# A change to a kernel

A Trainium2 kernel in raw Bass. Each change is traced through the code before it is run; then its result is given, and at the end why.

## The inputs

From the reference program:

~~~python
D_MODEL = 1024
BATCH = 1
SEQ = 512
DEPTH = 2
N_MIXERS = 2
N_A = (DEPTH + 1) // 2
N_B = DEPTH // 2
SSM_EXPAND = 2
D_INNER = SSM_EXPAND * D_MODEL
SSM_HEAD_DIM = 64
SSM_HEADS = D_INNER // SSM_HEAD_DIM
SSM_GROUPS = 8
SSM_HPG = SSM_HEADS // SSM_GROUPS
SSM_STATE = 128
CONV_K = 4
CONV_DIM = D_INNER + 2 * SSM_GROUPS * SSM_STATE
SSM_IN_DIM = D_INNER + CONV_DIM + SSM_HEADS
NORM_GROUP = D_INNER // SSM_GROUPS
CHUNK = 128
DT_MIN = 0.001
DT_MAX = 0.1
MLA_HEADS = 16
Q_LORA = 384
KV_LORA = 256
QK_NOPE = 64
QK_ROPE = 32
V_DIM = 64
QK_DIM = QK_NOPE + QK_ROPE
MLA_IN_DIM = Q_LORA + KV_LORA + QK_ROPE
ROPE_THETA = 10000.0
Q_BLOCK = 128
D_FF = 2816
EPS = 1e-6
DEPTH_2 = 1
HEAD_DIM = 64
BLOCK = 128
SWA_Q_HEADS = 8
SWA_KV_HEADS = 2
SWA_GROUP = SWA_Q_HEADS // SWA_KV_HEADS
WINDOW = 128
SWA_WIDTH = SWA_Q_HEADS * HEAD_DIM
KV_WIDTH = SWA_KV_HEADS * HEAD_DIM
LRU_WIDTH = D_MODEL // 4
LRU_BLOCKS = 8
LRU_BLOCK_W = LRU_WIDTH // LRU_BLOCKS
CONV_WIDTH = 4
LRU_C = 8.0
def setup_inputs(seed=0):
    out = dict(first_inputs(seed))
    for name, value in second_inputs(seed + 1).items():
        if name != "x":
            out[name + "_2"] = value
    return out
def setup_inputs(seed=0):
    import zlib
    import numpy as np
    out = dict(_drawn_inputs(seed))
    spreads = {}
    factors = {'mla_q_a_norm': 5.921,
     'mla_kv_a_norm': 3.462,
     'mla_q_norm': 5.507,
     'mla_k_norm': 5.454,
     'lru_ba_2': 64.0,
     'lru_bx_2': 50.66,
     'b_router_group_2': 18.292,
     'b_router_expert_2': 53.933,
     'norm_ffn_2': 2.84,
     'sinks_2': 3.836,
     'conv_b_2': 5.262}
    for name, (base, spread) in spreads.items():
        noise = np.random.default_rng([zlib.crc32(name.encode()), seed]).standard_normal(out[name].shape)
        drawn = base * np.exp(spread * noise) if base else spread * noise
        out[name] = jnp.asarray(drawn.astype(out[name].dtype))
    for name, factor in factors.items():
        out[name] = (out[name] * factor).astype(out[name].dtype)
    return out
~~~

## The kernel

This version passes the check below. Parts that the changes do not touch are left out, as marked.

~~~python
import concourse.bass as bass
import concourse.mybir as mybir
from concourse.alu_op_type import AluOpType as ALU
F32 = mybir.dt.float32
F32R = mybir.dt.float32r
I32 = mybir.dt.int32
ACT = mybir.ActivationFunctionType
AX = mybir.AxisListType.X
P = 128
T = 512
NT = T // P
D = 1024
# ... lines 13 to 18 left out
GROUPS, HG, HEAD_P, STATE = 8, 4, 64, 128
CONV_DIM = D_INNER + 2 * GROUPS * STATE
CONV_TILES = CONV_DIM // P
CONV_K = 4
SSM_HEADS = GROUPS * HG
MLA_HEADS, Q_LORA, KV_LORA, NOPE, ROPE, V_DIM = 16, 384, 256, 64, 32, 64
QK = NOPE + ROPE
HR = ROPE // 2
LQ, LK = Q_LORA // P, KV_LORA // P
# ... lines 28 to 38 left out
SLOTS = 4
UNIT = 8 * P
# ... lines 41 to 43 left out
def span(n):
    return slice(n * P, (n + 1) * P)
# ... lines 46 to 72 left out
        self.te, self.ve, self.ae, self.ge, self.se = nc.tensor, nc.vector, nc.scalar, nc.gpsimd, nc.sync
        self.base = (nc.sbuf_base + 63) // 64 * 64
# ... lines 75 to 82 left out
    def up(self, name, key, by=1):
        sem = self.sem(name)
        name, full = SHARED.get(name, name), name
        self.counts[name] += by
        self.seen[full, key] = self.counts[name]
        return sem, by
    def at(self, name, key):
        sem = self.sem(name)
        if self.values:
            return sem, self.values[name, key]
        return sem, 1
    def last(self, name):
        return self.sem(name), self.counts[SHARED.get(name, name)]
    def sb(self, name, shape, dt=F32):
        size = 4
        for n in shape[1:]:
            size *= n
        if size >= 1024:
            self.base = (self.base + 63) // 64 * 64
        self.n_names += 1
        t = self.nc.alloc_sbuf_tensor_at(f"{name}_{self.n_names}", list(shape), dt, offset=self.base)
        self.base += (size + 31) // 32 * 32
        assert self.base <= self.nc.sbuf_usable_end, (name, self.base)
        return t
    def sb_both(self, name, shape):
        at = self.base
        rounded = self.sb(name, shape, F32R)
        self.base = at
# ... lines 111 to 117 left out
    k.unit_at[stage] = len(k.units)
    k.units += units
def columns(w, c, width=P, at=0):
    return w[:, c:c + width], 0, P, at
def plan(k):
    d = k.d
    k.unit_at = {}
# ... lines 125 to 127 left out
        for half in range(2):
# ... lines 129 to 148 left out
    mla = [([columns(m_in, (LQ + LK) * P, ROPE), columns(m_in, 0, P - ROPE, ROPE)], KD, 1)]
# ... lines 150 to 167 left out
def load_unit(k, u):
    se = k.se
    if u >= SLOTS:
        se.wait_ge(*k.at("unit", u - SLOTS))
    for ap, start, stride, c in k.units[u][0]:
        n, width = ap.shape[0] // P, ap.shape[1]
# ... lines 174 to 176 left out
    ge = k.ge
# ... lines 178 to 181 left out
    ae = k.ae
# ... lines 183 to 189 left out
    te = k.te
    x_hi, x_lo = x
    hi, lo = k.w_hi[:, u % SLOTS, span(b)], k.w_lo[:, u % SLOTS, span(b)]
# ... lines 193 to 195 left out
def matmul_unit(k, u, banks, rhs, start=True, stop=True):
    te = k.te
    _, kt, mt = k.units[u]
# ... lines 199 to 204 left out
    te = k.te
# ... lines 206 to 220 left out
def gain(k, stage, m):
    return k.col("norm_w", NORM_AT[stage] * KD + m)
def norm_tensor(k, stage):
    te = k.te
# ... lines 225 to 233 left out
    ae = k.ae
# ... lines 235 to 241 left out
    ve = k.ve
# ... lines 243 to 254 left out
    ae = k.ae
# ... lines 256 to 265 left out
def residual_vector(k, tag, m, bank, gate, following=None, rows=None):
    ve = k.ve
# ... lines 268 to 276 left out
    ve = k.ve
# ... lines 278 to 285 left out
    ae = k.ae
# ... lines 287 to 292 left out
def tables(k):
# ... lines 294 to 320 left out
def setup_tiles(k):
    sb = k.sb
    k.bank = [k.nc.alloc_psum_tensor(f"bank{b}", [P, T], F32) for b in range(8)]
# ... lines 324 to 328 left out
    k.ring_at = k.base
# ... lines 330 to 332 left out
    k.nr = sb("norm_r", [P, T])
# ... lines 334 to 351 left out
    k.acs_rows = k.nc.dram_tensor("acs_rows", [SSM_HEADS, T], F32).ap()
# ... lines 353 to 356 left out
    k.table = sb("table", [P, 3, P])
    k.masks = sb("masks", [P, 5 * P])
    k.base = k.stage_at
def setup_pool(k):
    ge = k.ge
# ... lines 362 to 369 left out
    ge.affine_select(out=k.ident[:, :], in_=k.ident[:, :], compare_op=ALU.not_equal, fill=1.0, base=0, pattern=[[-1, P]],
                     channel_multiplier=1).then_inc(*k.up("const", "ident"))
    ge.affine_select(out=k.causal01[:, :], in_=k.causal01[:, :], compare_op=ALU.is_ge, fill=0.0, base=0, pattern=[[1, P]],
                     channel_multiplier=-1).then_inc(*k.up("const", "causal01"))
    for n, sign in ((1, -1), (3, 1)):
        ge.affine_select(out=masks[:, span(n)], in_=masks[:, span(n)], compare_op=ALU.is_ge, fill=NEG, base=0, pattern=[[-sign, P]],
                         channel_multiplier=sign).then_inc(*k.up("const", "masks"))
    split_pool(k, 0, 2)
def setup_sync(k):
    for tt in range(NT):
        k.se.dma_start(k.xn[:, tt, :], k.d["x"][0, span(tt), :]).then_inc(*k.up("load x", tt, 16))
def setup_scalar(k, placed):
    ae = k.ae
    ae.wait_ge(*k.at("const", "table"))
    for t, r, n, ap in placed:
        first = (t, r) == (0, 0)
# ... lines 386 to 398 left out
    ae = k.ae
# ... lines 400 to 402 left out
    ae = k.ae
# ... lines 404 to 408 left out
    te = k.te
# ... lines 410 to 418 left out
    te = k.te
    if m >= 4:
        te.wait_ge(*k.at("x", ("setup", m - 4)))
    for tt in range(NT):
        ins = te.transpose(k.bank[3 + m % 4][:, span(tt)], k.xn[:, tt, span(m)], k.ident[:, :])
    ins.then_inc(*k.up("turned", ("x", m)))
def column_tensor(k):
    te = k.te
# ... lines 427 to 429 left out
        ins = te.transpose(k.bank[6][:, span(t)], k.table[:, t, :], k.ident[:, :])
    ins.then_inc(*k.up("turned", "table"))
def setup_vector(k):
    ve = k.ve
# ... lines 434 to 459 left out
    ve = k.ve
    ve.tensor_copy(k.x[:, m, :], k.bank[3 + m % 4][:, :]).then_inc(*k.up("x", ("setup", m)))
def column_vector(k):
    ve = k.ve
# ... lines 464 to 469 left out
    k.base = k.mod_end_at if with_mod else k.stage_at
# ... lines 471 to 486 left out
    u0 = k.unit_at[stage]
    split_pool(k, u0 + 2, u0 + 2 * HALF_UNITS + 2)
def ffn_tensor(k, stage):
    te = k.te
    for half in range(2):
        u0, down = ffn_units(k, stage, half)
# ... lines 493 to 533 left out
    ae = k.ae
    for half in range(2):
        u0, down = ffn_units(k, stage, half)
# ... lines 537 to 559 left out
    ae = k.ae
# ... lines 561 to 565 left out
    ve = k.ve
    for half in range(2):
        u0, down = ffn_units(k, stage, half)
# ... lines 569 to 600 left out
    ve = k.ve
# ... lines 602 to 607 left out
    ve = k.ve
# ... lines 609 to 613 left out
    k.base = k.stage_at
# ... lines 615 to 621 left out
    ae = k.ae
    if (tiles, j) != ((0, 1), 0):
        before = (tiles, j - 1) if j else ((tiles[0] - 2, tiles[1] - 2), HALF_FF)
# ... lines 625 to 630 left out
    ve = k.ve
# ... lines 632 to 639 left out
    te = k.te
    te.wait_ge(*k.at("mod added", ((6, 7), HALF_FF)))
    for n in range(first, last):
        ins = te.matmul(k.bank[7 if n < MOD_EARLY else 0][:, n:n + SUM_COPIES], k.mod_acc[:, span(n)], k.ones[:, 0:SUM_COPIES], start=True, stop=True)
    ins.then_inc(*k.up("mod summed", last))
def mod_take_vector(k, first, last):
    ve = k.ve
# ... lines 647 to 649 left out
    ve = k.ve
# ... lines 651 to 658 left out
    te = k.te
# ... lines 660 to 663 left out
def projection_vector(k, tag, u0, gate, bank=lambda m: DOWN_BANKS[m % 2]):
# ... lines 665 to 673 left out
    ae = k.ae
# ... lines 675 to 677 left out
    ae.activation(e, e, ACT.Exp, scale=-1.0).then_inc(*k.up("softplus a", (key, 1)))
# ... lines 679 to 681 left out
    ve = k.ve
# ... lines 683 to 694 left out
    sb = k.sb
    k.base = k.stage_at
# ... lines 697 to 721 left out
def ssm_sync(k):
    se = k.se
# ... lines 724 to 740 left out
def ssm_sums_sync(k, g, c):
    se = k.se
    if g or c >= 2:
        before = (g, c - 2) if c >= 2 else (g - 1, c + 2)
# ... lines 745 to 747 left out
    sums = k.acs_rows[g * HG:(g + 1) * HG, span(c)]
    se.dma_start(k.acs_b[:, c % 2, :, :], sums.partition_broadcast(P)).then_inc(*k.up(f"acs load {c % 2}", (g, c), 16))
def ssm_pool(k):
    ge = k.ge
# ... lines 752 to 754 left out
    ge.affine_select(out=k.pick[:, :], in_=k.pick[:, :], compare_op=ALU.not_equal, fill=1.0, base=-(P - 1), pattern=[[0, P]],
                     channel_multiplier=1).then_inc(*k.up("pick", 1))
# ... lines 757 to 783 left out
    ge = k.ge
# ... lines 785 to 790 left out
    te = k.te
    u0 = k.unit_at["ssm"]
# ... lines 793 to 801 left out
        ins = te.transpose(k.bank[5][:, P + c * SSM_HEADS:P + (c + 1) * SSM_HEADS], k.acs_t[:, span(c)], k.ident[0:SSM_HEADS, 0:SSM_HEADS])
# ... lines 803 to 852 left out
    te = k.te
# ... lines 854 to 864 left out
        ins = block(k, u, n, SSM_OUT_BANKS[m], (k.y_hi[:, t, :], k.y_lo[:, t, :]), t == 0, t == 2 * KD - 1)
# ... lines 866 to 868 left out
    te = k.te
    grp = k.grp[:, g % 2]
    if g or c:
        before = (g, c - 1) if c else (g - 1, NT - 1)
# ... lines 873 to 883 left out
    te = k.te
# ... lines 885 to 895 left out
        ins = te.matmul(o, k.xdt[:, h, :], k.lt[:, h, :], start=c == 0, stop=True)
# ... lines 897 to 902 left out
    ae, d = k.ae, k.d
    u0 = k.unit_at["ssm"]
# ... lines 905 to 972 left out
    u0 = ssm_unit(k, GROUPS, 0)
# ... lines 974 to 976 left out
    ae = k.ae
# ... lines 978 to 980 left out
    ae = k.ae
# ... lines 982 to 986 left out
def ssm_take_scalar(k, g, n):
    ae = k.ae
# ... lines 989 to 991 left out
    else:
# ... lines 993 to 995 left out
        ae.activation(k.conv[:, n % 2, :], k.u[:, n % 2, CONV_K - 1:], ACT.Identity, bias=k.col("ssm_conv_b", tile),
                      scale=k.col("ssm_conv_w", CONV_TILES * 3 + tile)).then_inc(*k.up("conv tap", (g, n)))
def ssm_silu_scalar(k, g, n):
    ae = k.ae
# ... lines 1000 to 1007 left out
    ve = k.ve
    u0 = k.unit_at["ssm"]
# ... lines 1010 to 1053 left out
    u0 = ssm_unit(k, GROUPS, 0)
# ... lines 1055 to 1090 left out
    ve = k.ve
# ... lines 1092 to 1104 left out
    ve = k.ve
# ... lines 1106 to 1111 left out
        ins = ve.scalar_tensor_tensor(k.conv[:, b, :], k.u[:, b, i:i + T], k.col("ssm_conv_w", CONV_TILES * i + tile), k.conv[:, b, :], ALU.mult, ALU.add)
        ins.then_inc(*(k.up("conv", (g, n)) if i == CONV_K - 2 else k.up("conv step", (g, n, i))))
def ssm_seg_vector(k, g, c):
    ve = k.ve
# ... lines 1116 to 1122 left out
def ssm_decays_vector(k, g, c, unit):
    ve = k.ve
# ... lines 1125 to 1139 left out
    ve.tensor_tensor(k.lt[:, :, :], k.seg[:, :, :], k.bank[2][:, 2 * P:3 * P].unsqueeze(1).broadcast_to([P, HG, P]), ALU.mult).then_inc(*k.up("lt", (g, c)))
# ... lines 1141 to 1143 left out
    ve = k.ve
# ... lines 1145 to 1154 left out
    ve = k.ve
# ... lines 1156 to 1164 left out
    ve = k.ve
# ... lines 1166 to 1169 left out
class RowAttention:
    def __init__(self, k, window=False, turns=1, lo_at=None, prob_at=None, like=None):
        self.k, self.window, self.turns = k, window, turns
# ... lines 1173 to 1207 left out
    def scores_tensor(self, key, banks, q, kk, extra, before=None):
        k, te = self.k, self.k.te
# ... lines 1210 to 1219 left out
    def scores_vector(self, key, turn, banks, scale, sink=None):
        k, ve = self.k, self.k.ve
        for b, tiles in enumerate(self.score_banks()):
# ... lines 1223 to 1225 left out
            ve.tensor_reduce(self.top[:, turn, i:i + len(tiles)], scores, AX, ALU.max).then_inc(*k.up("top", (key, b)))
        ve.wait_ge(*k.last("top"))
        top = self.top[:, turn, :]
        if sink is not None:
            ve.tensor_tensor(top, top, sink.broadcast_to([P, NT]), ALU.max).then_inc(*k.up("top", (key, "sink")))
            ve.wait_ge(*k.last("top"))
        ve.tensor_scalar(self.less[:, turn, :], top, -scale, None, ALU.mult).then_inc(*k.up("less", key))
    def weights_scalar(self, key, turn, banks, scale, sink=None, before=None, before_banks=3):
        k, ae = self.k, self.k.ae
# ... lines 1235 to 1243 left out
    def sums_vector(self, key, turn, sink=False):
        k, ve = self.k, self.k.ve
# ... lines 1246 to 1253 left out
    def weights_pool(self, key, turn):
        k, ge = self.k, self.k.ge
        ge.wait_ge(*k.at("sum", key))
        for i in range(NT):
            own = self.own_weights(turn, i)
            ge.tensor_scalar(own, own, self.total[:, turn, i:i + 1], None, ALU.mult).then_inc(*k.up("normal weights", key))
    def weights_vector(self, key, turn):
        k, ve = self.k, self.k.ve
# ... lines 1262 to 1265 left out
    def turn_tensor(self, key, turn, b, bank, normal="normal weights"):
        k, te = self.k, self.k.te
        te.wait_ge(*k.at(normal, key))
        for j, i0, n, at in self.turn_banks()[b]:
# ... lines 1270 to 1274 left out
    def turned(self, t, turn, b):
        return t[:, turn % self.turns, b * T:b * T + self.turned_width(b)]
    def turned_scalar(self, key, turn, b, bank):
        k, ae = self.k, self.k.ae
        ae.wait_ge(*k.at("T", (key, b)))
        ae.activation(self.turned(self.turned_hi, turn, b), k.bank[bank][:, 0:self.turned_width(b)], ACT.Copy).then_inc(*k.up("turned hi", (key, b)))
    def turned_vector(self, key, turn, b, bank):
        k, ve = self.k, self.k.ve
        ve.wait_ge(*k.at("turned hi", (key, b)))
        ve.tensor_tensor(self.turned(self.turned_lo, turn, b), k.bank[bank][:, 0:self.turned_width(b)],
                         self.turned(self.turned_hi, turn, b).bitcast(F32), ALU.subtract).then_inc(*k.up("turned lo", (key, b)))
    def output_tensor(self, key, turn, bank, first, value):
        k, te = self.k, self.k.te
# ... lines 1288 to 1292 left out
        for m, (b, j, i, n, at) in enumerate(pieces):
            if b not in ready:
                te.wait_ge(*k.at("turned lo", (key, b)))
# ... lines 1296 to 1298 left out
            for p, (w, x) in enumerate(((v_hi, hi), (v_hi, lo), (v_lo, hi))):
                ins = te.matmul(out[:, i * P:(i + n) * P], w, x, start=first and m == 0 and p == 0, stop=not first and m == len(pieces) - 1 and p == 2)
        ins.then_inc(*k.up("PV", key))
SCORE_BANKS, TURN_BANKS, OUT_BANK = (2, 3, 4), (5, 6, 4), 7
def mla_tiles(k):
    sb = k.sb
    k.base = o_at = k.mod_end_at
    k.o_hi = sb("o_hi", [P, KD, T], F32R)
# ... lines 1307 to 1313 stand in the diff
    k.freq = sb("freq", [P, HR])
    k.ss = sb("ss", [P, 3 * NT])
    k.rr = sb("rr", [P, 3 * NT])
    k.attention = RowAttention(k, lo_at=k.sum_at, prob_at=k.h_at)
    k.cos = sb("cos", [P, NT, HR])
    k.sin = sb("sin", [P, NT, HR])
    k.base = o_at
    k.krt = sb("krt", [ROPE, T])
    k.pos_row = sb("pos_row", [NT, P], I32)
    k.pos_f = sb("pos_f", [NT, P])
# ... lines 1324 to 1348 stand in the diff
    norm_tensor(k, "mla")
    te.wait_ge(*k.at("angle", "pos f"))
    te.transpose(k.bank[3][:, 0:NT], k.pos_f[:, :], k.ident[0:NT, 0:NT]).then_inc(*k.up("turned", "positions"))
    busy_tensor(k, 4, 8)
    for m in range(2, LQ + LK + 1):
        te.wait_ge(*k.at("latent", m - 2))
        matmul_unit(k, u0 + m, [m % 2], k.h)
        if m == 2:
            for tt in range(NT):
                ins = te.transpose(k.bank[2][:, tt * ROPE:(tt + 1) * ROPE], k.krt[:, span(tt)], k.ident[0:ROPE, 0:ROPE])
            ins.then_inc(*k.up("turned", "k rope"))
# ... lines 1360 to 1362 left out
        elif m == 4:
            mla_squares_tensor(k, "q_a", 2)
    mod_sum_tensor(k, 0, 4)
    mla_squares_tensor(k, "kv_a", 0)
# ... lines 1367 to 1378 stand in the diff
            mod_sum_tensor(k, 14 + 7 * h, 21 + 7 * h)
        if h < MLA_HEADS:
            for name in ("k", "q"):
                te.wait_ge(*k.at(name + "t lo", h))
            k.attention.scores_tensor(h, SCORE_BANKS, lambda i: [k.qt[:, half, span(i)] for half in range(2)],
                                      lambda j, n: [k.kt[:, half, j * P:(j + n) * P] for half in range(2)], lambda i, j, n: causal_keys(k, i),
                                      before=(lambda b: k.at("turned lo", (h - 2, 2)) if b == 2 and h >= 2 else k.at("weights", (h - 1, b))) if h else None)
        if h:
# ... lines 1387 to 1394 stand in the diff
            mod_sum_tensor(k, at, at + 10)
        if h:
            if h < MLA_HEADS:
                te.wait_ge(*k.at("weights", (h, 2)))
            k.attention.turn_tensor(h - 1, (h - 1) % 2, 2, TURN_BANKS[2])
        if h + 1 < MLA_HEADS:
            mla_turn_tensor(k, h + 1)
        if h:
            mla_output_tensor(k, h - 1)
    te.wait_ge(*k.at("o lo", MLA_HEADS // 2 - 1))
    projection_tensor(k, "mla", u0 + LQ + LK + 1, lambda n: (k.o_hi[:, n, :], k.o_lo[:, n, :]))
def mla_squares_tensor(k, name, m):
# ... lines 1407 to 1427 stand in the diff
            te.wait_ge(*k.at(name + "t lo", h - 1))
        elif name == "q":
            te.wait_ge(*k.at("k rope", 0))
        for tt in range(NT):
            ins = te.transpose(k.bank[TURN_BANKS[b]][0:QK, span(tt)], t[:, tt, :], k.ident[:, :])
        ins.then_inc(*k.up("turned " + name, h))
def causal_keys(k, i):
    at = 2 if i else 3
    return [(k.ident_r[:, :], k.causal_r[:, at * P:(at + 2) * P])]
def mla_output_tensor(k, h):
    te = k.te
    first = h % 2 == 0
# ... lines 1440 to 1442 left out
        te.wait_ge(*k.at("mod", ("sum", MOD_EARLY)))
    te.wait_ge(*k.at("vn", h))
    k.attention.output_tensor(h, h % 2, OUT_BANK, first, lambda j: [flat((k.v_first if first else k.v_second)[:, half, j, :, :]) for half in range(2)])
def mla_scalar(k):
# ... lines 1447 to 1452 stand in the diff
    ae.dma_start(k.wkv[:, :, :], d["mla_w_kv_b"][0].rearrange("(k p) m -> p k m", p=P)).then_inc(*k.up("load mla", "all", 16))
    exp_tables(k)
    inverse_rms_scalar(k, "mla", D, 7)
    ae.wait_ge(*k.at("angle", 9))
    ae.activation(k.sin[:, :, :], k.sin[:, :, :], ACT.Sin).then_inc(*k.up("angles", 0))
    ae.activation(k.cos[:, :, :], k.cos[:, :, :], ACT.Sin).then_inc(*k.up("angles", 1))
    exp_tables(k)
    mla_square_scalar(k, "q_a", 0)
    ae.wait_ge(*k.at("turned", "k rope"))
    ae.activation(k.rope_sq[:, :, :], k.rope_bank, ACT.Square).then_inc(*k.up("sq q", "k rope"))
    mla_square_scalar(k, "q_a", 1)
    mla_inverse_scalar(k, "k rope", NT, ROPE)
    mla_square_scalar(k, "q_a", 2)
    mla_latent_rms_scalar(k, "q_a", 6, LQ)
    mla_square_scalar(k, "kv_a", 0)
# ... lines 1468 to 1477 stand in the diff
        if h:
            for b in range(2):
# ... lines 1480 to 1487 stand in the diff
            mla_turned_scalar(k, h - 1, 2)
        if h + 1 < MLA_HEADS:
            mla_turn_scalar(k, h + 1)
        if h + 2 < MLA_HEADS:
            mla_inverse_scalar(k, h + 2, 3 * NT, NOPE)
        if h and h % 2 == 0:
            ae.wait_ge(*k.at("PV", h - 1))
            ae.activation(k.o_hi[:, h // 2 - 1, :], k.bank[OUT_BANK][:, :], ACT.Copy).then_inc(*k.up("o hi", h // 2 - 1))
    projection_scalar(k, "mla", u0 + LQ + LK + 1)
def mla_square_scalar(k, name, m):
    ae, k0 = k.ae, 0 if name == "q_a" else LQ
    ae.wait_ge(*k.at("latent", 1 + k0 + m))
    if name == "kv_a":
        ae.wait_ge(*k.at("ones read", ("q_a", m)))
    ae.activation(k.squares[name, m], k.latent[:, k0 + m, :], ACT.Square).then_inc(*k.up("square", (name, m)))
def mla_latent_rms_scalar(k, name, bank, n):
    ae, r = k.ae, k.latent_r[name]
    ae.wait_ge(*k.at("ones read", (name, n - 1)))
    ae.activation(r, k.bank[bank][:, :], ACT.Ln, bias=k.eps[:, 0:1], scale=1.0 / (n * P)).then_inc(*k.up("log", name))
    ae.wait_ge(*k.last("log"))
    ae.activation(r, r, ACT.Exp, scale=-0.5).then_inc(*k.up("inverse rms", name))
def mla_turned_scalar(k, h, b):
    if h and b == 0:
        k.ae.wait_ge(*k.at("PV", h - 1))
    k.attention.turned_scalar(h, h % 2, b, TURN_BANKS[b])
def mla_inverse_scalar(k, key, cols, n):
    ae = k.ae
    ae.wait_ge(*k.at("sums", key))
# ... lines 1516 to 1529 stand in the diff
    ae.copy(k.vst[:, h % 2, :, :], k.kv_bank[:, :, NOPE:]).then_inc(*k.up("v stored", h))
def mla_turn_scalar(k, h):
    ae = k.ae
    for t, name, b in ((k.kt, "k", 0), (k.qt, "q", 1)):
        ae.wait_ge(*k.at("turned " + name, h))
# ... lines 1535 to 1541 stand in the diff
    split_vector(k, u0 + 2)
# ... lines 1543 to 1548 stand in the diff
    mla_latent_vector(k, 1, 0)
    split_vector(k, u0 + 4)
    mla_angles_vector(k)
    mla_latent_vector(k, 2, 1)
    split_vector(k, u0 + 5)
    ve.wait_ge(*k.at("sq q", "k rope"))
    ve.tensor_reduce(k.ss[:, 0:NT], k.rope_sq[:, :, :], AX, ALU.add).then_inc(*k.up("sums", "k rope"))
    ve.wait_ge(*k.at("rr", "k rope"))
    kr = k.kr[:, :, :]
    ve.tensor_tensor(kr, k.rope_bank, k.rr[:, 0:NT].unsqueeze(2).broadcast_to([P, NT, ROPE]), ALU.mult).then_inc(*k.up("k rope", 0))
    ve.wait_ge(*k.last("k rope"))
    ve.wait_ge(*k.at("load gains", "all"))
    ve.tensor_tensor(kr, kr, k.gain[:, 1, NOPE:QK].unsqueeze(1).broadcast_to([P, NT, ROPE]), ALU.mult).then_inc(*k.up("k rope", 1))
    mla_latent_vector(k, 3, 2)
    split_vector(k, u0 + 6)
    mla_latent_vector(k, 4, LQ)
    split_vector(k, u0 + 7)
# ... lines 1566 to 1576 stand in the diff
        if h < MLA_HEADS:
            k.attention.scores_vector(h, h % 2, SCORE_BANKS, QK ** -0.5)
        if h:
            for b in range(2):
                k.attention.turned_vector(h - 1, (h - 1) % 2, b, TURN_BANKS[b])
        if h < MLA_HEADS:
            k.attention.sums_vector(h, h % 2)
        if h + 2 < MLA_HEADS:
# ... lines 1585 to 1591 left out
        if h and h % 2 == 0:
            pair = h // 2 - 1
            ve.wait_ge(*k.at("o hi", pair))
            ve.tensor_tensor(k.o_lo[:, pair, :], k.bank[OUT_BANK][:, :], k.o_hi[:, pair, :].bitcast(F32), ALU.subtract).then_inc(*k.up("o lo", pair))
    mod_take_vector(k, MOD_EARLY, 48)
    mod_end_vector(k)
    projection_vector(k, "mla", k.unit_at["mla"] + LQ + LK + 1, lambda m: 1.0)
def mla_latent_vector(k, place, m):
    ve = k.ve
    dst, rows = (k.latent[:, m, :], P) if m < LQ + LK else (k.krt[:, :], ROPE)
    ve.wait_ge(*k.at("unit", k.unit_at["mla"] + place))
    ve.tensor_tensor(dst, k.bank[place % 2][0:rows, :], k.nr[0:rows, :], ALU.mult).then_inc(*k.up("latent", place))
def mla_scaled_vector(k, name, k0, n):
    ve = k.ve
# ... lines 1606 to 1611 stand in the diff
    for n in range(HR):
        k.ve.memset(k.freq[:, n:n + 1], float(inv_freq[n])).then_inc(*k.up("angle", "freq"))
def mla_angles_vector(k):
    ve = k.ve
    ve.wait_ge(*k.at("turned", "positions"))
    ve.tensor_copy(k.pos[:, :], k.bank[3][:, 0:NT]).then_inc(*k.up("angle", "pos"))
    ve.wait_ge(*k.last("angle"))
    angle, turns = k.angle[:, 0], k.angle[:, 1]
    full = [P, NT, HR]
    ve.tensor_tensor(angle, k.pos[:, :].unsqueeze(2).broadcast_to(full), k.freq[:, :].unsqueeze(1).broadcast_to(full), ALU.mult).then_inc(*k.up("angle", 0))
    ve.wait_ge(*k.last("angle"))
    ve.tensor_scalar(turns, angle, 1.0 / (2 * PI), 12582912.0, ALU.mult, ALU.add).then_inc(*k.up("angle", 1))
    ve.wait_ge(*k.last("angle"))
    ve.tensor_scalar(turns, turns, -12582912.0, None, ALU.add).then_inc(*k.up("angle", 2))
    ve.wait_ge(*k.last("angle"))
    ve.scalar_tensor_tensor(angle, turns, -TWO_PI_HI, angle, ALU.mult, ALU.add).then_inc(*k.up("angle", 3))
    ve.wait_ge(*k.last("angle"))
    ve.scalar_tensor_tensor(angle, turns, -TWO_PI_LO, angle, ALU.mult, ALU.add).then_inc(*k.up("angle", 4))
    ve.wait_ge(*k.last("angle"))
    ve.tensor_scalar(k.sin[:, :, :], angle, 3.1415925, -3.1415925, ALU.min, ALU.max).then_inc(*k.up("angle", 5))
    ve.wait_ge(*k.last("angle"))
    ve.tensor_scalar(angle, angle, PI / 2, None, ALU.add).then_inc(*k.up("angle", 6))
    ve.wait_ge(*k.last("angle"))
    ve.tensor_scalar(turns, angle, PI, -2 * PI, ALU.is_gt, ALU.mult).then_inc(*k.up("angle", 7))
    ve.wait_ge(*k.last("angle"))
# ... lines 1637 to 1667 stand in the diff
def mla_pool(k):
    ge, u0 = k.ge, k.unit_at["mla"]
    split_pool(k, u0 + 2, u0 + LQ + LK + 1)
# ... lines 1671 to 1706 stand in the diff
    ge.wait_ge(*k.at("v stored", h))
    if h >= 2:
        ge.wait_ge(*k.at("PV", h - 2))
    ge.tensor_copy(hi, k.vst[:, h % 2, :, :]).then_inc(*k.up("vn", (h, "hi")))
    ge.wait_ge(*k.last("vn"))
    ge.tensor_tensor(lo, k.vst[:, h % 2, :, :], hi.bitcast(F32), ALU.subtract).then_inc(*k.up("vn", h))
# ... lines 1713 to 1715 left out
HEADS = [("swa", q, kv) for q in range(SWA_HEADS // SWA_KV) for kv in range(SWA_KV)] + [("fox", i, e) for i in range(FOX_HEADS // 2) for e in range(2)]
# ... lines 1717 to 1721 left out
Y_PARTS = {"y a": (0, 4), "y b": (4, 2), "y c": (6, 2)}
def mixer_tiles(k):
    sb = k.sb
    k.base = k.stage_at
# ... lines 1726 to 1734 left out
    at = k.base
    k.dist = sb("dist", [P, 3 * P])
    k.window = sb("window", [P, 3 * P])
    after, k.base = k.base, at
    k.y_last = sb("y_last", [P, T])
    k.base = after
# ... lines 1741 to 1747 left out
    at = k.base
    k.gates = sb("gates", [P, 2, 2, P])
    k.um = sb("u", [P, CONV_K - 1 + T])
    k.base = at
# ... lines 1752 to 1756 left out
    after, k.base = k.base, k.h_at
# ... lines 1758 to 1760 left out
    k.base = after
def mixer_sync(k):
    se, d, u0 = k.se, k.d, k.unit_at["mixer"]
    for u in range(u0, u0 + SLOTS):
        load_unit(k, u)
    se.wait_ge(*k.at("gates set", 0))
    se.dma_start(k.bf[:, :], d["fox_bf_2"].rearrange("a h -> h a")).then_inc(*k.up("load mixer", "all", 16))
    se.dma_start(k.sinks[:, :], d["sinks_2"][0].partition_broadcast(P)).then_inc(*k.up("load mixer", "all", 16))
    for n, w in enumerate(("lru_wa_2", "lru_wx_2")):
        for blk in range(LRU // LB):
            q = blk % (P // LB) * LB
            se.dma_start(k.gates[q:q + LB, n, blk * LB // P, q:q + LB], d[w][0, blk]).then_inc(*k.up("load gates", "all", 16))
# ... lines 1773 to 1778 left out
def projected(k, n):
    j = MIXER_ORDER[n]
    return k.at("logits", 0) if j == N_TILES else k.at("qk lo", n) if j in Q_TILES + K_TILES else k.at("proj", n)
def swa_head(s):
    _, q, kv = HEADS[s]
    return q + 4 * kv
def mixer_pool(k):
    ge, u0 = k.ge, k.unit_at["mixer"]
# ... lines 1787 to 1790 left out
    for sign, base in ((1, P), (-1, -1)):
        ge.wait_ge(*k.last("window set"))
        ge.affine_select(out=k.window[:, :], in_=k.window[:, :], compare_op=ALU.is_ge, fill=NEG, base=base,
                         pattern=[[-sign, 3 * P]], channel_multiplier=sign).then_inc(*k.up("window set", "all"))
# ... lines 1795 to 1803 left out
        for half in range(2):
            fill_pool(k, k.vals[:, t, half, :, 1, :], 0.0, "zeros set")
    split_pool(k, u0 + 4, k.unit_at["moe"] + 2)
def mixer_tensor(k):
    te, u0 = k.te, k.unit_at["mixer"]
    norm_tensor(k, "mixer")
    first_units(k, "mixer", (u0, u0 + 1), (0, 1))
    for n in range(2, N_TILES + 1):
        te.wait_ge(*projected(k, n - 2))
# ... lines 1813 to 1815 left out
        if n in (4, 9):
            c = (4, 9).index(n)
            te.wait_ge(*k.at("lru conv", c))
            if c == 0:
                te.wait_ge(*k.at("load gates", "all"))
# ... lines 1821 to 1825 left out
        if n == FIRST_STEP - 1:
            for t, j in enumerate(V_TILES):
# ... lines 1828 to 1830 left out
                ins.then_inc(*k.up("turned", ("v", t)))
# ... lines 1832 to 1843 left out
def mixer_step_tensor(k, s):
    te = k.te
# ... lines 1846 to 1865 left out
    if 1 <= s <= len(HEADS):
        rows, _, turns = rows_of(k, s - 1)
        for b in range(len(turns)):
            if turns[b] == 1 and HEADS[s - 2][0] == "swa":
                te.wait_ge(*projected(k, N_TILES - 1))
            elif s >= 2:
                te.wait_ge(*k.at("turned lo", (("mix", s - 2), b)))
# ... lines 1873 to 1876 left out
    te = k.te
# ... lines 1878 to 1891 left out
    te = k.te
# ... lines 1893 to 1896 left out
def mixer_out_first_tensor(k):
    te, u0 = k.te, k.unit_at["mixer"] + N_TILES + 1
    k0, n_tiles = Y_PARTS["y b"]
# ... lines 1900 to 1906 left out
    te, u0 = k.te, k.unit_at["mixer"] + N_TILES + 1
# ... lines 1908 to 1923 left out
    ae, u0 = k.ae, k.unit_at["mixer"]
# ... lines 1925 to 1969 left out
def mixer_step_scalar(k, s):
    ae = k.ae
# ... lines 1972 to 1975 left out
    if 1 <= s <= len(HEADS):
        rows, _, turns = rows_of(k, s - 1)
# ... lines 1978 to 1994 left out
def y_squares_scalar(k, name):
    ae = k.ae
    k0, n = Y_PARTS[name]
# ... lines 1998 to 2014 left out
def y_hi_scalar(k, name):
    ae = k.ae
    k0, n = Y_PARTS[name]
# ... lines 2018 to 2021 left out
    ae = k.ae
# ... lines 2023 to 2045 left out
        ae.activation(sc, la, ACT.Exp, scale=2.0).then_inc(*k.up("lru a2", c))
# ... lines 2047 to 2165 left out
def mixer_step_vector(k, s):
# ... lines 2167 to 2173 left out
    if 1 <= s <= len(HEADS):
        before, _, turns = rows_of(k, s - 1)
# ... lines 2176 to 2184 left out
def y_scale_vector(k, name):
    ve = k.ve
    k0, n = Y_PARTS[name]
# ... lines 2188 to 2203 left out
TURN = {unit: n for n, unit in enumerate(UNITS_USED)}
# ... lines 2205 to 2271 left out
def moe_load(k, b, i, expert):
    se, d, n = k.se, k.d, TURN[b, i]
# ... lines 2274 to 2282 left out
def moe_sync(k):
    se = k.se
# ... lines 2285 to 2687 left out
def slot_weights_vector(k):
    ve = k.ve
    by_tile = lambda t: t.rearrange("p (t c) b -> p t c b", c=2)
# ... lines 2691 to 2795 left out
def build(nc, ins, out, values):
# ... lines 2797 to 2846 left out
    table = {}
# ... lines 2848 to 2870 left out
~~~

## The check

Each version is built for the chip and then run in the instruction-level simulator with its race detector on. The run must end, and the outputs must be finite and agree with the reference within bounds. A version can fail by a data race, a semaphore race, a deadlock, NaN or inf, wrong values, a read of memory that it has not written, or a refusal by the build. The simulator fills memory that was never written with NaN and refuses most reads of bytes that still belong to an earlier tile.

## Change 1, to the kernel above

~~~diff
--- before.py
+++ after.py
@@ -1307,7 +1307,8 @@
     k.o_lo = sb("o_lo", [P, KD, T], F32R)
     k.wq = sb("wq", [P, LQ, MLA_HEADS * QK])
     k.wkv = sb("wkv", [P, LK, MLA_HEADS * (NOPE + V_DIM)])
-    k.gain = sb("gain", [P, 2, QK])
+    k.kc = sb("kc", [P, NT, QK])
+    k.gain_col = sb("gain_col", [QK, 3])
     k.pos = sb("pos", [P, NT])
     k.latent = sb("latent", [P, LQ + LK, T])
     k.t4 = sb("t4", [P, 4, NT, HR])
@@ -1324,25 +1325,38 @@
     k.angle = sb("angle", [P, 2, NT, HR])
     k.rope_sq = sb("rope_sq", [P, NT, ROPE])
     k.kr = sb("kr", [P, NT, ROPE])
+    k.gain = sb("gain", [P, 2, QK])
     k.base = k.h_at + 2 * 11 * P * 4
-    k.qc = sb("qc", [P, NT, QK])
-    k.kc = sb("kc", [P, NT, QK])
+    k.qc = [sb("qc", [P, NT, 2, QK])]
     k.vst = sb("vst", [P, 2, NT, V_DIM])
     k.v_first = sb("v_first", [P, 2, NT, 2, V_DIM], F32R)
     k.v_second = sb("v_second", [P, 2, NT, 2, V_DIM], F32R)
     k.qt = sb("qt", [QK, 2, T], F32R)
     k.kt = sb("kt", [QK, 2, T], F32R)
     assert k.base <= k.h_end
+    k.base = k.ring_at + late_out_unit(k) % SLOTS * UNIT * 4
+    k.qc.append(sb("qc", [P, NT, 2, QK]))
+    k.turns = k.nr[:, :].rearrange("p (n a c) -> p n a c", n=4, a=2 * NT)
     sq4 = flat(k.nsq[:, :, :])
     by_tile = lambda t, n: t.rearrange("p (a b) -> p a b", a=n)
-    k.q_bank, k.kv_bank = by_tile(k.bank[0][:, 0:NT * QK], NT), by_tile(k.bank[1][:, :], NT)
+    k.q_banks = [by_tile(k.bank[b][:, 0:NT * QK], NT) for b in (0, 3)]
+    k.kv_bank = by_tile(k.bank[1][:, :], NT)
     k.rope_bank = by_tile(k.bank[2][:, 0:NT * ROPE], NT)
     k.squares = {("q_a", 0): k.nsq[:, 0, :], ("q_a", 1): k.nsq[:, 1, :], ("q_a", 2): k.nacc[:, :], ("kv_a", 0): k.nsq[:, 0, :], ("kv_a", 1): k.nsq[:, 1, :]}
     k.latent_r = {"q_a": k.nht[:, 0, :], "kv_a": k.nht[:, 1, :]}
     k.q_sq, k.k_sq = by_tile(sq4[:, 0:NT * QK], NT), by_tile(sq4[:, T:T + NT * NOPE], NT)
 def mla_sync(k):
     for u in range(k.unit_at["mla"], k.unit_at["ffn11"]):
+        if u == late_out_unit(k):
+            k.se.wait_ge(*k.at("turned q", MLA_HEADS - 1))
         load_unit(k, u)
+def late_out_unit(k):
+    return k.unit_at["mla"] + LQ + LK + 1 + SLOTS - 1
+def q_bank(k, s):
+    return k.q_banks[1 if s == 1 else 0]
+def query_at(k, s):
+    first = 2 * NT // 2 * (s % 2)
+    return k.qc[s // 2 % 2][:, :, :, :].rearrange("p a b c -> p (a b) c")[:, first:first + NT, :]
 def mla_tensor(k):
     te, u0 = k.te, k.unit_at["mla"]
     first_units(k, "mla", (u0, u0 + 1), (0, 1))
@@ -1367,12 +1381,13 @@
     mla_squares_tensor(k, "kv_a", 1)
     te.wait_ge(*k.at("load mla", "all"))
     te.wait_ge(*k.at("latent scaled", ("q_a", LQ - 1)))
-    mla_project_tensor(k, 0, "q")
+    mla_queries_tensor(k, 0)
     te.wait_ge(*k.at("latent scaled", ("kv_a", LK - 1)))
-    mla_project_tensor(k, 0, "kv")
+    mla_keys_tensor(k, 0)
     mod_sum_tensor(k, 4, 14)
-    mla_project_tensor(k, 1, "q")
-    mla_project_tensor(k, 1, "kv")
+    mla_queries_tensor(k, 1)
+    mla_queries_tensor(k, 2)
+    mla_keys_tensor(k, 1)
     mla_turn_tensor(k, 0)
     for h in range(MLA_HEADS + 1):
         if h < 2:
@@ -1387,8 +1402,9 @@
             for b in range(2):
                 k.attention.turn_tensor(h - 1, (h - 1) % 2, b, TURN_BANKS[b])
         if h + 2 < MLA_HEADS:
-            mla_project_tensor(k, h + 2, "q")
-            mla_project_tensor(k, h + 2, "kv")
+            if h + 3 < MLA_HEADS:
+                mla_queries_tensor(k, h + 3)
+            mla_keys_tensor(k, h + 2)
         elif h < MLA_HEADS:
             at = MOD_EARLY + 10 * (h + 2 - MLA_HEADS)
             te.wait_ge(*k.at("normal", (MLA_HEADS - 1, "kv")))
@@ -1407,21 +1423,33 @@
     bank, n = (6, LQ) if name == "q_a" else (5, LK)
     k.te.wait_ge(*k.at("square", (name, m)))
     k.te.matmul(k.bank[bank][:, :], k.ones[:, :], k.squares[name, m], start=m == 0, stop=m == n - 1).then_inc(*k.up("ones read", (name, m)))
-def mla_project_tensor(k, h, name):
+def mla_queries_tensor(k, s):
     te = k.te
-    out, k0, n, w, width = (k.q_bank, 0, LQ, k.wq, QK) if name == "q" else (k.kv_bank, LQ, LK, k.wkv, NOPE + V_DIM)
+    if s >= 2:
+        te.wait_ge(*k.at("normal", (s - 2, "q")))
+    for t in range(2):
+        tt, out = 2 * (s % 2) + t, q_bank(k, s)[:, 2 * t:2 * t + 2, :].rearrange("p a b -> p (a b)")
+        for m in range(LQ):
+            ins = te.matmul(out, k.latent[:, m, span(tt)], k.wq[:, m, s // 2 * 2 * QK:(s // 2 + 1) * 2 * QK], start=m == 0, stop=m == LQ - 1)
+    ins.then_inc(*k.up("projected q", s))
+def mla_keys_tensor(k, h):
+    te, width = k.te, NOPE + V_DIM
     if h:
-        te.wait_ge(*k.at("normal", (h - 1, name)))
-        if name == "kv":
-            te.wait_ge(*k.at("v stored", h - 1))
+        te.wait_ge(*k.at("normal", (h - 1, "kv")))
+        te.wait_ge(*k.at("v stored", h - 1))
     for tt in range(NT):
-        for m in range(n):
-            ins = te.matmul(out[:, tt, :], k.latent[:, k0 + m, span(tt)], w[:, m, (h ^ 1) * width:((h ^ 1) + 1) * width], start=m == 0, stop=m == n - 1)
-    ins.then_inc(*k.up("projected " + name, h))
+        for m in range(LK):
+            ins = te.matmul(k.kv_bank[:, tt, :], k.latent[:, LQ + m, span(tt)], k.wkv[:, m, (h ^ 1) * width:((h ^ 1) + 1) * width], start=m == 0, stop=m == LK - 1)
+    ins.then_inc(*k.up("projected kv", h))
 def mla_turn_tensor(k, h):
     te = k.te
-    for t, name, b in ((k.kc, "k", 0), (k.qc, "q", 1)):
-        te.wait_ge(*k.at(name + "c", h))
+    query = k.qc[h // 2 % 2][:, :, 1 - h % 2, :]
+    for t, name, b in ((k.kc[:, :, :], "k", 0), (query, "q", 1)):
+        if name == "k":
+            te.wait_ge(*k.at("normal", (h, "kv")))
+            te.wait_ge(*k.at("kc", "rope"))
+        else:
+            te.wait_ge(*k.at("qc", h // 2 * 2 + 1))
         if h >= 2:
             te.wait_ge(*k.at("turned lo", (h - 2, b)))
         elif h:
@@ -1447,6 +1475,8 @@
     ae, d, u0 = k.ae, k.d, k.unit_at["mla"]
     ae.wait_ge(*k.at("x", (("ffn10", 1), KD - 1)))
     ae.dma_start(k.pos_row[:, :], d["positions"].rearrange("a (c p) -> (a c) p", p=P)).then_inc(*k.up("load positions", "all", 16))
+    for n, name in enumerate(("mla_q_norm", "mla_k_norm")):
+        ae.dma_start(k.gain_col[:, n:n + 1], d[name].rearrange("a h -> h a")).then_inc(*k.up("load gain columns", "all", 16))
     ae.dma_start(k.gain[:, 0, :], d["mla_q_norm"][0].partition_broadcast(P)).then_inc(*k.up("load gains", "all", 16))
     ae.dma_start(k.gain[:, 1, :], d["mla_k_norm"][0].partition_broadcast(P)).then_inc(*k.up("load gains", "all", 16))
     ae.dma_start(k.wq[:, :, :], d["mla_w_q_b"][0].rearrange("(k p) m -> p k m", p=P)).then_inc(*k.up("load mla", "all", 16))
@@ -1468,10 +1498,13 @@
     mla_square_scalar(k, "kv_a", 1)
     mla_latent_rms_scalar(k, "kv_a", 5, LK)
     mla_query_scalar(k, 0)
+    mla_inverse_scalar(k, -1, 2 * NT, NOPE)
+    mla_query_scalar(k, 1)
     mla_keys_scalar(k, 0)
     mla_inverse_scalar(k, 0, 3 * NT, NOPE)
-    mla_query_scalar(k, 1)
+    mla_query_scalar(k, 2)
     mla_keys_scalar(k, 1)
+    ae.wait_ge(*k.at("gain column", 1))
     mla_turn_scalar(k, 0)
     mla_inverse_scalar(k, 1, 3 * NT, NOPE)
     for h in range(MLA_HEADS + 1):
@@ -1480,8 +1513,8 @@
                 mla_turned_scalar(k, h - 1, b)
         if h < MLA_HEADS:
             k.attention.weights_scalar(h, h % 2, SCORE_BANKS, QK ** -0.5, before=h - 2 if h >= 2 else None)
-        if h + 2 < MLA_HEADS:
-            mla_query_scalar(k, h + 2)
+        if h + 3 < MLA_HEADS:
+            mla_query_scalar(k, h + 3)
         if h + 2 < MLA_HEADS:
             mla_keys_scalar(k, h + 2)
         if h:
@@ -1516,14 +1549,16 @@
     ae.activation(k.rr[:, 0:cols], k.ss[:, 0:cols], ACT.Ln, scale=1.0 / n, bias=k.eps[:, 0:1]).then_inc(*k.up("rr log", key))
     ae.wait_ge(*k.last("rr log"))
     ae.activation(k.rr[:, 0:cols], k.rr[:, 0:cols], ACT.Exp, scale=-0.5).then_inc(*k.up("rr", key))
-def mla_query_scalar(k, h):
+def mla_query_scalar(k, s):
     ae = k.ae
-    ae.wait_ge(*k.at("projected q", h))
-    ae.wait_ge(*k.at("sums", h - 1 if h else "k rope"))
-    ae.activation(k.q_sq, k.q_bank, ACT.Square).then_inc(*k.up("sq q", h))
+    ae.wait_ge(*k.at("projected q", s))
+    ae.wait_ge(*k.at("sums", s - 2 if s else "k rope"))
+    ae.activation(k.q_sq, q_bank(k, s), ACT.Square).then_inc(*k.up("sq q", s))
 def mla_keys_scalar(k, h):
     ae = k.ae
     ae.wait_ge(*k.at("projected kv", h))
+    if h:
+        ae.wait_ge(*k.at("sums", h - 1))
     ae.activation(k.k_sq, k.kv_bank[:, :, 0:NOPE], ACT.Square).then_inc(*k.up("sq k", h))
     if h >= 2:
         ae.wait_ge(*k.at("vn", h - 2))
@@ -1535,7 +1570,10 @@
         if h:
             ae.wait_ge(*k.at("S", (h - 1, 2)))
             ae.wait_ge(*k.at(name + "t lo", h - 1))
-        ae.copy(t[:, 0, :], k.bank[TURN_BANKS[b]][0:QK, :]).then_inc(*k.up(name + "t hi", h))
+        if name == "k":
+            ae.copy(t[:, 0, :], k.bank[TURN_BANKS[b]][0:QK, :]).then_inc(*k.up("kt hi", h))
+        else:
+            ae.activation(t[:, 0, :], k.bank[TURN_BANKS[b]][0:QK, :], ACT.Copy, scale=k.gain_col[:, 2:3]).then_inc(*k.up("qt hi", h))
 def mla_vector(k):
     ve = k.ve
     u0 = k.unit_at["mla"]
@@ -1543,6 +1581,7 @@
     ve.wait_ge(*k.at("load positions", "all"))
     ve.tensor_copy(k.pos_f[:, :], k.pos_row[:, :]).then_inc(*k.up("angle", "pos f"))
     mla_frequencies_vector(k)
+    mla_gain_vector(k)
     ve.wait_ge(*k.at("inverse rms", "mla"))
     mla_latent_vector(k, 0, LQ + LK)
     split_vector(k, u0 + 3)
@@ -1566,11 +1605,12 @@
     mla_scaled_vector(k, "q_a", 0, LQ)
     mla_latent_vector(k, 5, LQ + 1)
     mla_scaled_vector(k, "kv_a", LQ, LK)
-    for h in range(2):
-        mla_sums_vector(k, h)
-        if h:
+    for i in range(-1, 2):
+        mla_sums_vector(k, i)
+        if i == 1:
+            ve.wait_ge(*k.last("gain column"))
             mla_turn_vector(k, 0)
-        mla_normalise_vector(k, h)
+        mla_normalise_vector(k, i)
     for h in range(MLA_HEADS + 1):
         if h == 1:
             mod_take_vector(k, 0, MOD_EARLY)
@@ -1606,6 +1646,11 @@
     ve.wait_ge(*k.at("inverse rms", name))
     for m in range(n):
         ve.scalar_tensor_tensor(k.latent[:, k0 + m, :], k.latent[:, k0 + m, :], k.col(name, m), k.latent_r[name], ALU.mult, ALU.mult).then_inc(*k.up("latent scaled", (name, m)))
+def mla_gain_vector(k):
+    ve = k.ve
+    ve.memset(k.gain_col[NOPE:QK, 2:3], 1.0).then_inc(*k.up("gain column", 0))
+    ve.wait_ge(*k.at("load gain columns", "all"))
+    ve.tensor_tensor(k.gain_col[0:NOPE, 2:3], k.gain_col[0:NOPE, 0:1], k.gain_col[0:NOPE, 1:2], ALU.mult).then_inc(*k.up("gain column", 1))
 def mla_frequencies_vector(k):
     import numpy as np
     inv_freq = np.float32(1.0) / np.float32(10000.0) ** (np.arange(0, ROPE, 2, dtype=np.float32) / np.float32(ROPE))
@@ -1637,31 +1682,42 @@
     ve.tensor_tensor(angle, angle, turns, ALU.add).then_inc(*k.up("angle", 8))
     ve.wait_ge(*k.last("angle"))
     ve.tensor_scalar(k.cos[:, :, :], angle, 3.1415925, -3.1415925, ALU.min, ALU.max).then_inc(*k.up("angle", 9))
-def mla_sums_vector(k, h):
-    ve = k.ve
-    ve.wait_ge(*k.at("sq q", h))
-    ve.wait_ge(*k.at("sq k", h))
-    ve.wait_ge(*k.at("rr", h - 1 if h else "k rope"))
-    ve.tensor_reduce(k.ss[:, 0:NT], k.q_sq[:, :, 0:NOPE], AX, ALU.add).then_inc(*k.up("sums", (h, 0)))
-    ve.tensor_reduce(k.ss[:, NT:2 * NT], k.q_sq[:, :, NOPE:QK], AX, ALU.add).then_inc(*k.up("sums", (h, 1)))
-    ve.tensor_reduce(k.ss[:, 2 * NT:3 * NT], k.k_sq, AX, ALU.add).then_inc(*k.up("sums", (h, 2)))
-    ve.wait_ge(*k.last("sums"))
-    ve.tensor_scalar(k.ss[:, NT:2 * NT], k.ss[:, NT:2 * NT], float(NOPE // ROPE), None, ALU.mult).then_inc(*k.up("sums", h))
-def mla_normalise_vector(k, h):
-    ve = k.ve
+def mla_sums_vector(k, i):
+    ve, s = k.ve, i + 1
+    if i >= 0:
+        ve.wait_ge(*k.at("sq k", i))
+    ve.wait_ge(*k.at("rr", i - 1 if s else "k rope"))
+    if s < MLA_HEADS:
+        ve.wait_ge(*k.at("sq q", s))
+        ve.tensor_reduce(k.ss[:, 0:NT], k.q_sq[:, :, 0:NOPE], AX, ALU.add).then_inc(*k.up("sums", (i, 0)))
+        ve.tensor_reduce(k.ss[:, NT:2 * NT], k.q_sq[:, :, NOPE:QK], AX, ALU.add).then_inc(*k.up("sums", (i, 1)))
+    if i >= 0:
+        ve.tensor_reduce(k.ss[:, 2 * NT:3 * NT], k.k_sq, AX, ALU.add).then_inc(*k.up("sums", i))
+    if s < MLA_HEADS:
+        ve.wait_ge(*k.last("sums"))
+        ve.tensor_scalar(k.ss[:, NT:2 * NT], k.ss[:, NT:2 * NT], float(NOPE // ROPE), None, ALU.mult).then_inc(*k.up("sums", i))
+def mla_normalise_vector(k, i):
+    ve, s = k.ve, i + 1
     by = lambda n, width: k.rr[:, n * NT:(n + 1) * NT].unsqueeze(2).broadcast_to([P, NT, width])
-    ve.wait_ge(*k.at("rr", h))
-    if h:
-        ve.wait_ge(*k.at("turned q", h - 1))
-        ve.wait_ge(*k.at("turned k", h - 1))
-    ve.tensor_tensor(k.qc[:, :, 0:NOPE], k.q_bank[:, :, 0:NOPE], by(0, NOPE), ALU.mult).then_inc(*k.up("normal", (h, "q")))
-    ve.tensor_tensor(k.qc[:, :, NOPE:QK], k.q_bank[:, :, NOPE:QK], by(1, ROPE), ALU.mult).then_inc(*k.up("normal", (h, "q")))
-    ve.tensor_tensor(k.kc[:, :, 0:NOPE], k.kv_bank[:, :, 0:NOPE], by(2, NOPE), ALU.mult).then_inc(*k.up("normal", (h, "kv")))
+    ve.wait_ge(*k.at("rr", i))
+    if s < MLA_HEADS:
+        if s >= 4:
+            ve.wait_ge(*k.at("turned q", s // 2 * 2 - 3))
+        query, bank = query_at(k, s), q_bank(k, s)
+        ve.tensor_tensor(query[:, :, 0:NOPE], bank[:, :, 0:NOPE], by(0, NOPE), ALU.mult).then_inc(*k.up("normal", (i, "q")))
+        ve.tensor_tensor(query[:, :, NOPE:QK], bank[:, :, NOPE:QK], by(1, ROPE), ALU.mult).then_inc(*k.up("normal", (i, "q")))
+    if i >= 1:
+        ve.wait_ge(*k.at("turned k", i - 1))
+    if i >= 0:
+        ve.tensor_tensor(k.kc[:, :, 0:NOPE], k.kv_bank[:, :, 0:NOPE], by(2, NOPE), ALU.mult).then_inc(*k.up("normal", (i, "kv")))
 def mla_turn_vector(k, h):
     ve = k.ve
     for t, name, b in ((k.kt, "k", 0), (k.qt, "q", 1)):
         ve.wait_ge(*k.at(name + "t hi", h))
-        ve.tensor_tensor(t[:, 1, :], k.bank[TURN_BANKS[b]][0:QK, :], t[:, 0, :].bitcast(F32), ALU.subtract).then_inc(*k.up(name + "t lo", h))
+        if name == "k":
+            ve.tensor_tensor(t[:, 1, :], k.bank[TURN_BANKS[b]][0:QK, :], t[:, 0, :].bitcast(F32), ALU.subtract).then_inc(*k.up("kt lo", h))
+        else:
+            ve.scalar_tensor_tensor(t[:, 1, :], k.bank[TURN_BANKS[b]][0:QK, :], k.gain_col[:, 2:3], t[:, 0, :].bitcast(F32), ALU.mult, ALU.subtract).then_inc(*k.up("qt lo", h))
 def fill_pool(k, out, value, name):
     p, n, width = out.shape
     k.ge.tensor_scalar(out, k.ones[0:p, 0:width].unsqueeze(1).broadcast_to([p, n, width]), value, 0.0, ALU.mult, ALU.add).then_inc(*k.up(name, "fill"))
@@ -1671,36 +1727,42 @@
     ge.wait_ge(*k.at("k rope", 1))
     ge.wait_ge(*k.at("angles", 1))
     split_pool(k, u0 + LQ + LK + 1, u0 + LQ + LK + 3)
-    mla_rotate_pool(k, k.kr[:, :, :], k.kc[:, :, NOPE:QK], "kc", "rope", k.at("unit", u0 + LQ + LK))
+    mla_rotate_pool(k, k.kr[:, :, :], k.kc[:, :, NOPE:QK], [t[:, :, :] for t in (k.cos, k.sin, k.cos, k.sin)], "kc", "rope")
+    mla_tables_pool(k)
     for half in range(2):
         for n, values in enumerate((k.v_first, k.v_second)):
             fill_pool(k, values[:, half, :, n, :], 0.0, "vn")
-    mla_normalise_pool(k, 0)
-    mla_normalise_pool(k, 1)
+    for s in range(3):
+        mla_queries_pool(k, s)
     for h in range(MLA_HEADS):
         mla_values_pool(k, h)
         k.attention.weights_pool(h, h % 2)
-        if h + 2 < MLA_HEADS:
-            mla_normalise_pool(k, h + 2)
+        if h + 3 < MLA_HEADS:
+            mla_queries_pool(k, h + 3)
     split_pool(k, u0 + LQ + LK + 3, k.unit_at["ffn11"] + 2)
-def mla_rotate_pool(k, x, out, name, key, free=None):
+def mla_rotate_pool(k, x, out, tables, name, key):
     ge = k.ge
     x1, x2 = x[:, :, 0:HR], x[:, :, HR:ROPE]
-    for n, (half, table) in enumerate(((x1, k.cos), (x2, k.sin), (x2, k.cos), (x1, k.sin))):
-        ge.tensor_tensor(k.t4[:, n], half, table[:, :, :], ALU.mult).then_inc(*k.up("rotate", (key, n)))
+    for n, half in enumerate((x1, x2, x2, x1)):
+        ge.tensor_tensor(k.t4[:, n], half, tables[n], ALU.mult).then_inc(*k.up("rotate", (key, n)))
     ge.wait_ge(*k.last("rotate"))
-    if free:
-        ge.wait_ge(*free)
     ge.tensor_tensor(out[:, :, 0:HR], k.t4[:, 0], k.t4[:, 1], ALU.subtract).then_inc(*k.up(name, (key, 1)))
     ge.tensor_tensor(out[:, :, HR:ROPE], k.t4[:, 2], k.t4[:, 3], ALU.add).then_inc(*k.up(name, key))
     ge.wait_ge(*k.last(name))
-def mla_normalise_pool(k, h):
+def mla_tables_pool(k):
     ge = k.ge
-    ge.wait_ge(*k.at("normal", (h, "kv")))
-    ge.tensor_tensor(k.qc[:, :, :], k.qc[:, :, :], k.gain[:, 0, :].unsqueeze(1).broadcast_to([P, NT, QK]), ALU.mult).then_inc(*k.up("qc", (h, 0)))
-    ge.tensor_tensor(k.kc[:, :, 0:NOPE], k.kc[:, :, 0:NOPE], k.gain[:, 1, 0:NOPE].unsqueeze(1).broadcast_to([P, NT, NOPE]), ALU.mult).then_inc(*k.up("kc", h))
-    ge.wait_ge(*k.last("qc"))
-    mla_rotate_pool(k, k.qc[:, :, NOPE:QK], k.qc[:, :, NOPE:QK], "qc", h)
+    ge.wait_ge(*k.at("latent", LQ + LK))
+    ge.wait_ge(*k.at("load gains", "all"))
+    first, second = (k.gain[:, 0, NOPE + n * HR:NOPE + (n + 1) * HR].unsqueeze(1).broadcast_to([P, NT, HR]) for n in range(2))
+    for n, (table, gains) in enumerate(((k.cos, first), (k.sin, second), (k.cos, second), (k.sin, first))):
+        for x in range(2):
+            ge.tensor_tensor(k.turns[:, n, x:2 * NT:2, :], table[:, :, :], gains, ALU.mult).then_inc(*k.up("query tables", 0))
+    ge.wait_ge(*k.last("query tables"))
+def mla_queries_pool(k, s):
+    ge, first = k.ge, s % 2 * NT
+    ge.wait_ge(*k.at("normal", (s - 1, "q")))
+    x = query_at(k, s)[:, :, NOPE:QK]
+    mla_rotate_pool(k, x, x, [k.turns[:, n, first:first + NT, :] for n in range(4)], "qc", s)
 def mla_values_pool(k, h):
     ge = k.ge
     hi, lo = ((k.v_first, k.v_second)[h % 2][:, half, :, 1 - h % 2, :] for half in range(2))
~~~

### Trace

1. Inventory, in diff order.
 - Tiles: `kc` leaves the h region; `gain_col` [96,3] is new; `gain` moves over `o_hi`. `qc` becomes two [P,4,2,96] tiles, the second in a weight ring slot. `k.turns` aliases `k.nr`. The second query bank is 3.
 - Sync: unit u0+9 waits for `turned q` 15.
 - Tensor: queries are projected per head pair and token half s; `mla_turn_tensor` gets new waits.
 - Scalar: gain column loads, `mla_inverse_scalar(-1)`, queries three ahead, a scaled copy for qt.
 - Vector: `mla_gain_vector`, sums and normalise by i with s=i+1, a scaled subtraction for qt lo.
 - Pool: query tables, rotation by s; `free` and the gain multiplies are removed.

2. Do the layouts agree? For s=0, `tt` is 0,1 and the weight columns are 0:192 (heads 0,1), so bank rows are (t0,h0),(t0,h1),(t1,h0),(t1,h1). `query_at` takes rows 0:4 of (token, head); s=1 takes rows 4:8, tokens 2,3. s=15 takes columns 1344:1536, the last of 1536, into tile 7%2=1. Head h reads `1 - h % 2`, matching the `h ^ 1` used for keys. Each token's group is 192 columns and the bank holds 384 of 512. The m loop is innermost, so each `start` group finishes before the next clears bits. The layout agrees.

3. Is the arithmetic the same? Tables are cos·g1, sin·g2, cos·g2, sin·g1 against halves x1, x2, x2, x1, which gives x1·g1·cos − x2·g2·sin and x2·g2·cos + x1·g1·sin. Row 2t+x holds token t, matching `first = s%2*NT`. The key nope gain moves into the query column as q·k over rows 0:64, and rows 64:96 are 1.0. The key rope keeps its gain through `kr`. Score products are preserved.

4. Are the new operands legal? `gain_col[64:96]` starts at partition 64. The fp32 pointer scale belongs to the scalar engine's free affine, which the Trainium skill's ScalarE page allows as a [P,1] pointer. The builder's treatment of `ACT.Copy` with a pointer scale is not printed. The vector instruction has one PSUM tensor, one SBUF tensor and one pointer, starting at partition 0. Pool touches only SBUF. Both gain columns reach count 32 before the product, and scalar and vector wait for `gain column` before use.

5. Can bank 0 or 3 be overwritten early? s=0 writes bank 0 after `latent scaled` q_a 2, which follows latent 4, its last reader. s=1 writes bank 3; the positions copy is earlier on the vector queue than that wait. s=2 writes bank 0 after `normal (0,q)`, later than s=0's reads. s=3 waits `normal (1,q)`, which is s=2's reading. Squares are covered because normalise follows `rr`, `sums` and `sq q`. Scores of head 0 use bank 3 after the s=2 wait, which covers s=1's readers. Late mod sums wait `normal (15,kv)`, after s=15's normalise at i=14. Scalar and vector reads of one bank are ordered through `sums` and `rr`; for bank 1 the value copy precedes `rr` on the scalar queue.

6. Are q_sq, k_sq, ss and rr safe? Query square s waits `sums` s−2: s=1 waits −1, s=2 waits 0, s=15 waits 13. Keys wait `sums` h−1. Sums i wait `rr` i−1, and i=−1 waits `k rope`. Inverse −1 uses 8 columns; i=0 fills columns 8:12 before the first 12-column read. At i=15 only the key sum is new and columns 0:8 hold old finite data. The repeated key `sums`, i records its last increment. These close.

7. Is the ring slot free for `qc[1]`? The tile is 4·2·96·4 = 3072 bytes and a slot is 4096. `late_out_unit` is u0+9; its slot last held u0+5. Vector reaches s=2 only after `mla_latent_vector(k, 5, ...)` waited for unit u0+5, whose matmuls needed the split slot. Heads 14,15 use tile 1; `turned q` 15 precedes the load of u0+9, and later loads are behind it on sync. Pool splits u0+8 onward only after its head loop, so there is no cycle. This closes.

8. Do the other aliases hold? `turns` is 4·8·16 = 512 elements, exactly `nr`. Pool waits latent 5, the last `nr` reader in this stage. The next norm follows the projection, which depends on the last turned query. That same wait replaces `free` before the v fills and covers the h region. `kc` rope no longer needs `free` because `kc` left h. `gain` sits over `o_hi`, first written at h=2 after PV 1, hence `vn` 1, hence after the pool tables; the vector rope read is earlier still. `gain` is loaded after the last ffn10 x. The tile sizes change by 1536+32−768 = 800 bytes, and with `sb`'s rounding to 64 the fixed region grows 768 bytes; its total cannot be formed.

9. Are query tile reads and reuse ordered? s=4 and s=5 wait `turned q` 1, the last reader of pair 0. s=14 waits `turned q` 11, the last of pair 5, which is tile 1. Turning h waits `qc` h//2·2+1: h=0 and 1 wait 1, h=2 waits 3, h=15 waits 15. Pool in turn waited `normal (s-1,q)`, so nope columns are complete too. `kc` is protected by `turned k` i−1.

10. Is there a cycle? Before the loop, queries(2) needs `normal (0,q)`, which needs rr 0, sq q 1 and sq k 0, all issued before it. `qt hi` 0 needs turn 0 and qc 1, where pool needs only s=1. At h=1, turn 2 needs qc 3, issued by pool at h=0 after sum 0. At h=3, turn 4 needs qc 5, issued at h=2. At h=12, queries(15) waits `normal (13,q)`, issued at h=11. The vector lines between sums and turning are left out. Printed waits form no cycle.

11. In-place rotation: the products wait on `rotate` before writing x, and the wait on `qc` frees t4 for the next s. That satisfies the GPSIMD page's warning that consecutive Pool instructions are not a barrier.

12. Weighing: no race, stale read or cycle was found. The riskiest new access is vector writing `qc[1]` over ring slot (u0+9)%4, closed by latent 5's wait on unit u0+5 and sync's wait on `turned q` 15. What remains is the builder's view of the scaled Copy and 768 bytes of space. The forecast is a pass.

Verdict before the run: it passes the check (chance of passing: 84 in 100).

### Result

The version passed the check. It also gave the right result on a Trainium2 chip.

## Why change 1 passed

A near version failed with a semaphore race:

~~~text
SemaphoreRace: DVE (I-16067) waits for semaphore $180 load_gains >= 32, which can be met by Activation (I-15435) (incremented it to 16), Activation (I-15436) (incremented it to 32) and also by Activation (I-15437) (incremented it to 48), Activation (I-15438) (incremented it to 64): on hardware the wait may pass after either.
~~~

From that version to this one:

~~~diff
--- before.py
+++ after.py
@@ -1477,5 +1477,5 @@
     ae.dma_start(k.pos_row[:, :], d["positions"].rearrange("a (c p) -> (a c) p", p=P)).then_inc(*k.up("load positions", "all", 16))
     for n, name in enumerate(("mla_q_norm", "mla_k_norm")):
-        ae.dma_start(k.gain_col[:, n:n + 1], d[name].rearrange("a h -> h a")).then_inc(*k.up("load gains", "columns", 16))
+        ae.dma_start(k.gain_col[:, n:n + 1], d[name].rearrange("a h -> h a")).then_inc(*k.up("load gain columns", "all", 16))
     ae.dma_start(k.gain[:, 0, :], d["mla_q_norm"][0].partition_broadcast(P)).then_inc(*k.up("load gains", "all", 16))
     ae.dma_start(k.gain[:, 1, :], d["mla_k_norm"][0].partition_broadcast(P)).then_inc(*k.up("load gains", "all", 16))
@@ -1650,5 +1650,5 @@
     ve = k.ve
     ve.memset(k.gain_col[NOPE:QK, 2:3], 1.0).then_inc(*k.up("gain column", 0))
-    ve.wait_ge(*k.at("load gains", "columns"))
+    ve.wait_ge(*k.at("load gain columns", "all"))
     ve.tensor_tensor(k.gain_col[0:NOPE, 2:3], k.gain_col[0:NOPE, 0:1], k.gain_col[0:NOPE, 1:2], ALU.mult).then_inc(*k.up("gain column", 1))
 def mla_frequencies_vector(k):
@@ -1729,8 +1729,8 @@
     split_pool(k, u0 + LQ + LK + 1, u0 + LQ + LK + 3)
     mla_rotate_pool(k, k.kr[:, :, :], k.kc[:, :, NOPE:QK], [t[:, :, :] for t in (k.cos, k.sin, k.cos, k.sin)], "kc", "rope")
+    mla_tables_pool(k)
     for half in range(2):
         for n, values in enumerate((k.v_first, k.v_second)):
             fill_pool(k, values[:, half, :, n, :], 0.0, "vn")
-    mla_tables_pool(k)
     for s in range(3):
         mla_queries_pool(k, s)
~~~

The line that cures the race reported for the near version is the wait `k.at("load gain columns", "all")` in `mla_gain_vector`. Only the two `gain_col` loads add to that semaphore, 16 each, so 32 means that both columns have landed.

In the near version the same loads used `k.up("load gains", "columns", 16)`, the semaphore of the two broadcast loads into `k.gain`. Its message says so: the vector wait for `load_gains >= 32` can be met by I-15435 and I-15436, and also by I-15437 and I-15438. In the printed order these are likely the column loads and then the `k.gain` loads. All four are issued with no wait between them, so a count of 32 need not mean the columns. The product of the two columns could then read a column that has not arrived.

The rule that decides is in the message. The Trainium skill's DMA page supports it: completion is not FIFO per issuing engine, and DMAs in flight on one semaphore can fill each other's count.

The later `load gains` waits are for both remaining loads, the full 32 of their own semaphore. The diff also moves `mla_tables_pool` ahead of the fills; the message does not speak of that order. The other risky places hold too: in the new order `k.at("latent", LQ + LK)` guards `k.turns` over `k.nr` and also the fills over `h`, which the near version issued before that wait. `turned q` 15 guards `k.qc[1]` against the late weight load.

The trace in hindsight. The trace forecast a pass for mostly sound reasons. Steps 5 to 10 decided it by closing banks, aliases, reuse and cycles. Step 4 touched the near version's place with "Both gain columns reach count 32 before the product", which is true. It did not ask which other loads raise that semaphore, the point on which the near version failed. Recounted: 3072 bytes in a 4096-byte slot, slot of u0+9 equal to that of u0+5, 768 bytes of growth with `sb`'s rounding, `turned q` 11 for s=14.

The pass settles the doubts about the scaled `ACT.Copy` and the space. Step 10 rested partly on left-out vector lines between sums and turning, and step 8 could form no total.

To carry over. When a change adds DMA loads beside others already in flight, list every load that increments the awaited semaphore under any key. The awaited count must include each of them, except one whose increment is ordered after the wait or after the increments that the wait counts.
